# A change to a kernel

A Trainium2 kernel in Tile. Each change is traced through the code before it is run; then its result is given, and at the end why.

## The reference

~~~python
import numpy as np
def setup_inputs():
    batch, dim_i, dim_j, dim_k = 32, 256, 256, 128
    return {
        "x": np.random.randn(batch, dim_i).astype(np.float32),
        "y": np.random.randn(batch, dim_j).astype(np.float32),
        "weight": np.random.randn(dim_k, dim_i, dim_j).astype(np.float32),
    }
def reference(x: np.ndarray, y: np.ndarray, weight: np.ndarray) -> np.ndarray:
    return np.einsum('bi,bj,kij->bk', x, y, weight).astype(np.float32)
import numpy as _np_drawn
_drawn = setup_inputs
def setup_inputs():
    _np_drawn.random.seed(89404950)
    return _drawn()
~~~

## The kernel

This version passes the check below.

~~~python
from contextlib import ExitStack
import concourse.bass as bass
import concourse.tile as tile
from concourse import bass_utils, mybir
from concourse._compat import with_exitstack
from concourse.masks import make_identity
@with_exitstack
def kernel_body(
    ctx: ExitStack,
    tc: tile.TileContext,
    x: bass.AP,
    y: bass.AP,
    weight: bass.AP,
    out: bass.AP,
):
    nc = tc.nc
    P = 128
    f32 = mybir.dt.float32
    mult = mybir.AluOpType.mult
    add = mybir.AluOpType.add
    B, I = x.shape
    _, J = y.shape
    K, _, _ = weight.shape
    T = P // B
    IC = I // P
    G = K // T
    assert T * B == P and IC * P == I and G * T == K
    consts = ctx.enter_context(tc.tile_pool(name="consts", bufs=1))
    wpool = ctx.enter_context(tc.tile_pool(name="wpool", bufs=16))
    psx = ctx.enter_context(tc.tile_pool(name="psx", bufs=1, space=bass.MemoryType.PSUM))
    pso = ctx.enter_context(tc.tile_pool(name="pso", bufs=6, space=bass.MemoryType.PSUM))
    tmps = ctx.enter_context(tc.tile_pool(name="tmps", bufs=2))
    w_v = weight.rearrange("(t g) (p ic) j -> g p t (ic j)", t=T, ic=IC)
    x_sb = consts.tile([B, I], f32)
    nc.scalar.dma_start(out=x_sb, in_=x)
    y4 = consts.tile([P, J], f32)
    for t in range(T):
        nc.scalar.dma_start(out=y4[t * B:(t + 1) * B, :], in_=y)
    ident = consts.tile([B, B], f32)
    make_identity(nc, ident)
    xt_ps = psx.tile([P, IC, B], f32)
    for ic in range(IC):
        nc.tensor.transpose(out=xt_ps[:, ic, :], in_=x_sb[:, ic::IC], identity=ident)
    xT = consts.tile([P, IC, B], f32)
    nc.vector.tensor_copy(out=xT, in_=xt_ps)
    acc = consts.tile([P, G], f32)
    for g in range(G):
        wt = wpool.tile([P, T, IC, J], f32)
        pieces = [(0, T)] if g < G - 1 else [(0, 2), (2, 3), (3, 4)]
        for lo, hi in pieces:
            nc.sync.dma_start(
                out=wt[:, lo:hi, :, :].rearrange("p t ic j -> p t (ic j)"),
                in_=w_v[g][:, lo:hi, :],
            )
        ps = pso.tile([P, J], f32)
        for ic in range(IC):
            for t in range(T):
                nc.tensor.matmul(
                    out=ps[t * B:(t + 1) * B, :],
                    lhsT=xT[:, ic, :],
                    rhs=wt[:, t, ic, :],
                    start=(ic == 0), stop=(ic == IC - 1),
                )
        tmp = tmps.tile([P, J], f32)
        nc.vector.tensor_tensor_reduce(
            out=tmp, in0=ps, in1=y4, scale=1.0, scalar=0.0,
            op0=mult, op1=add, accum_out=acc[:, g:g + 1],
        )
    for t in range(T):
        eng = nc.sync if t % 2 == 0 else nc.scalar
        eng.dma_start(out=out[:, t * G:(t + 1) * G], in_=acc[t * B:(t + 1) * B, :])
_INS = ['x', 'y', 'weight']
_OUTS = [((32, 128), 'float32')]
def kernel(**inputs):
    import numpy as _np
    import concourse.bacc as _bacc
    import concourse.tile as _tile
    from concourse import mybir as _mybir
    from concourse.bass_utils import run_bass_kernel_spmd as _run
    nc = _bacc.Bacc("TRN2", target_bir_lowering=False, num_devices=1)
    arrays, args = {}, []
    for name in _INS:
        a = _np.ascontiguousarray(inputs[name])
        if a.dtype.kind in "iu":
            a = a.astype(_np.int64)
        arrays[f"in_{name}_dram"] = a
        args.append(nc.dram_tensor(f"in_{name}_dram", a.shape, _mybir.dt.from_np(a.dtype), kind="ExternalInput").ap())
    for i, (shape, dtype) in enumerate(_OUTS):
        dt = _mybir.dt.from_np(_np.dtype(dtype))
        args.append(nc.dram_tensor(f"out_{i}_dram", shape, dt, kind="ExternalOutput").ap())
    with _tile.TileContext(nc) as tc:
        kernel_body(tc, *args)
    r = _run(nc, [arrays], core_ids=[0])
    got = tuple(r.results[0][f"out_{i}_dram"] for i in range(len(_OUTS)))
    return got[0]
~~~

## The check

Each version is built for the chip and then run in the instruction-level simulator with its race detector on. The run must end, and the outputs must be finite and agree with the reference within bounds. A version can fail by a data race, a semaphore race, a deadlock, NaN or inf, wrong values, a read of memory that it has not written, or a refusal by the build. The simulator fills memory that was never written with NaN and refuses most reads of bytes that still belong to an earlier tile. Tile gives a tile its slot at its first write; tiles of one tag take their slots in the order in which the code first writes them, while other ready work may be reordered; a deadlock over slots is found when the kernel is built. The race detector takes semaphore waits and drains, with what follows from them, as order. Queue order serves between TensorE's matmuls and transposes, except in the row-tile case below; on another engine it does not order a compute instruction's write after an earlier compute instruction's read, whatever the distance. It also counts as data races, when nothing orders them, two engines on one PSUM bank and 32-partition quadrant, reads included; two matmuls from different row tiles of one tiling mode into one bank and quadrant; and two Pool instructions in which different Q7 cores both read or both write the same 16 partitions, the cores being counted from each operand's start partition. A wait on an engine's compute instruction covers its earlier compute instructions. Most reads of SBUF or PSUM bytes last written under another tensor's name are refused, padding included.

## Change 1, to the kernel above

~~~diff
--- before.py
+++ after.py
@@ -3,7 +3,9 @@
 import concourse.tile as tile
 from concourse import bass_utils, mybir
 from concourse._compat import with_exitstack
-from concourse.masks import make_identity
+UNITS = (8, 8, 6, 4, 3, 2, 1)
+LAST = ((0, 4), (4, 6), (6, 7), (7, 8))
+BANKS = 8
 @with_exitstack
 def kernel_body(
     ctx: ExitStack,
@@ -16,59 +18,191 @@
     nc = tc.nc
     P = 128
     f32 = mybir.dt.float32
+    bf16 = mybir.dt.bfloat16
     mult = mybir.AluOpType.mult
     add = mybir.AluOpType.add
     B, I = x.shape
     _, J = y.shape
     K, _, _ = weight.shape
-    T = P // B
-    IC = I // P
-    G = K // T
-    assert T * B == P and IC * P == I and G * T == K
-    consts = ctx.enter_context(tc.tile_pool(name="consts", bufs=1))
-    wpool = ctx.enter_context(tc.tile_pool(name="wpool", bufs=16))
-    psx = ctx.enter_context(tc.tile_pool(name="psx", bufs=1, space=bass.MemoryType.PSUM))
-    pso = ctx.enter_context(tc.tile_pool(name="pso", bufs=6, space=bass.MemoryType.PSUM))
-    tmps = ctx.enter_context(tc.tile_pool(name="tmps", bufs=2))
-    w_v = weight.rearrange("(t g) (p ic) j -> g p t (ic j)", t=T, ic=IC)
-    x_sb = consts.tile([B, I], f32)
-    nc.scalar.dma_start(out=x_sb, in_=x)
-    y4 = consts.tile([P, J], f32)
-    for t in range(T):
-        nc.scalar.dma_start(out=y4[t * B:(t + 1) * B, :], in_=y)
-    ident = consts.tile([B, B], f32)
-    make_identity(nc, ident)
-    xt_ps = psx.tile([P, IC, B], f32)
-    for ic in range(IC):
-        nc.tensor.transpose(out=xt_ps[:, ic, :], in_=x_sb[:, ic::IC], identity=ident)
-    xT = consts.tile([P, IC, B], f32)
-    nc.vector.tensor_copy(out=xT, in_=xt_ps)
-    acc = consts.tile([P, G], f32)
-    for g in range(G):
-        wt = wpool.tile([P, T, IC, J], f32)
-        pieces = [(0, T)] if g < G - 1 else [(0, 2), (2, 3), (3, 4)]
-        for lo, hi in pieces:
-            nc.sync.dma_start(
-                out=wt[:, lo:hi, :, :].rearrange("p t ic j -> p t (ic j)"),
-                in_=w_v[g][:, lo:hi, :],
+    KK = P // B
+    IP = P // KK
+    IC = I // IP
+    G = K // KK
+    Q = P // 32
+    assert KK * B == P and IP * KK == P and IC * IP == I and G * KK == K
+    assert sum(UNITS) == G and B == 32
+    sb = ctx.enter_context(tc.tile_pool(name="sb", bufs=1))
+    pp = ctx.enter_context(tc.tile_pool(name="pp", bufs=1, space=bass.MemoryType.PSUM))
+    w_v = weight.rearrange("(kk g) (ip ic) j -> g ip kk (ic j)", kk=KK, ic=IC)
+    w_sb = sb.tile([P, G, IC * J], bf16, name="w_sb")
+    w0 = sb.tile([P, IC * J], f32, name="w0")
+    x_sb = sb.tile([B, I], f32, name="x_sb")
+    y_sb = sb.tile([B, J], f32, name="y_sb")
+    ident = sb.tile([P, P], f32, name="ident")
+    mask = sb.tile([P, KK], f32, name="mask")
+    spread = sb.tile([B, B, KK], f32, name="spread")
+    x_rep = sb.tile([B, IC, IP, KK], f32, name="x_rep")
+    xt = sb.tile([P, IC, B], f32, name="xt")
+    xblk = sb.tile([P, IC, B, KK], bf16, name="xblk")
+    y4 = sb.tile([P, J], f32, name="y4")
+    tmp = sb.tile([P, G, J], bf16, name="tmp")
+    acc = sb.tile([P, G], f32, name="acc")
+    ps = pp.tile([P, BANKS, 2, J], f32, name="ps")
+    units, g = [], 0
+    for n in UNITS:
+        units.append([(h, min(2, g + n - h)) for h in range(g, g + n, 2)])
+        g += n
+    prods = [p for u in units for p in u]
+    sem_of = {}
+    for g0, n in prods[:-1]:
+        s = tc.alloc_semaphore(f"w{g0}")
+        for g in range(g0, g0 + n):
+            sem_of[g] = s
+    s_last = [tc.alloc_semaphore(f"wl{lo}") for lo, _ in LAST]
+    s_w0 = tc.alloc_semaphore("w0f")
+    s_x = tc.alloc_semaphore("x")
+    s_y = tc.alloc_semaphore("y")
+    s_out = tc.alloc_semaphore("out")
+    s_pool = tc.alloc_semaphore("pool")
+    s_act = tc.alloc_semaphore("act")
+    s_pe = tc.alloc_semaphore("pe")
+    s_dve = tc.alloc_semaphore("dve")
+    with tc.tile_critical():
+        def quarter(eng, q):
+            p0, p1 = q * P // 4, (q + 1) * P // 4
+            eng.dma_start(
+                out=w0[p0:p1, :], in_=w_v[0][p0 // KK:p1 // KK],
+            ).then_inc(s_w0, 16)
+        quarter(nc.sync, 0)
+        quarter(nc.scalar, 1)
+        quarter(nc.sync, 2)
+        quarter(nc.scalar, 3)
+        nc.scalar.dma_start(out=x_sb, in_=x).then_inc(s_x, 16)
+        nc.sync.dma_start(out=y_sb, in_=y).then_inc(s_y, 16)
+        def load(g):
+            if g < G - 1:
+                nc.gpsimd.dma_start(out=w_sb[:, g, :], in_=w_v[g]).then_inc(sem_of[g], 16)
+                return
+            for s, (lo, hi) in zip(s_last, LAST):
+                nc.gpsimd.dma_start(
+                    out=w_sb[:, g, lo * J:hi * J], in_=w_v[g][:, :, lo * J:hi * J],
+                ).then_inc(s, 16)
+        load(1)
+        load(2)
+        nc.gpsimd.memset(ident, 0.0).then_inc(s_pool, 1)
+        nc.gpsimd.affine_select(
+            out=ident, in_=ident, compare_op=mybir.AluOpType.not_equal, fill=1.0,
+            base=0, pattern=[[-1, P]], channel_multiplier=1,
+        )._wait_ge(s_pool, 1).then_inc(s_pool, 1)
+        for g in range(3, G):
+            load(g)
+        for h in range(2):
+            lo, hi = h * IC * J // 2, (h + 1) * IC * J // 2
+            c = nc.scalar.copy(out=w_sb[:, 0, lo:hi], in_=w0[:, lo:hi])
+            if h == 0:
+                c._wait_ge(s_w0, 64)
+            c.then_inc(s_act, 1)
+        v = nc.vector
+        n_dve = 0
+        def done(ins):
+            nonlocal n_dve
+            n_dve += 1
+            ins.then_inc(s_dve, 1)
+            return n_dve
+        x_cols = x_sb.rearrange("b (ip ic) -> b ic ip", ic=IC)
+        for ic in range(IC):
+            c = v.tensor_copy(
+                out=x_rep[:, ic, :, :],
+                in_=x_cols[:, ic, :].unsqueeze(2).to_broadcast([B, IP, KK]),
             )
-        ps = pso.tile([P, J], f32)
-        for ic in range(IC):
-            for t in range(T):
-                nc.tensor.matmul(
-                    out=ps[t * B:(t + 1) * B, :],
-                    lhsT=xT[:, ic, :],
-                    rhs=wt[:, t, ic, :],
-                    start=(ic == 0), stop=(ic == IC - 1),
-                )
-        tmp = tmps.tile([P, J], f32)
-        nc.vector.tensor_tensor_reduce(
-            out=tmp, in0=ps, in1=y4, scale=1.0, scalar=0.0,
-            op0=mult, op1=add, accum_out=acc[:, g:g + 1],
+            if ic == 0:
+                c._wait_ge(s_x, 16)
+            t_rep = done(c)
+        v.wait_ge(s_dve, t_rep)
+        for q in range(Q):
+            c = v.transpose(
+                out=xt[q * 32:(q + 1) * 32, :, :],
+                in_=x_rep[:, :, q * IP // Q:(q + 1) * IP // Q, :],
+            )
+            done(c)
+        c = v.tensor_copy(
+            out=spread, in_=ident[:B, :B].unsqueeze(2).to_broadcast([B, B, KK]),
         )
-    for t in range(T):
-        eng = nc.sync if t % 2 == 0 else nc.scalar
-        eng.dma_start(out=out[:, t * G:(t + 1) * G], in_=acc[t * B:(t + 1) * B, :])
+        c._wait_ge(s_pool, 2)
+        t_spread = done(c)
+        c = v.tensor_reduce(
+            out=mask, in_=ident.rearrange("p (ip kk) -> p kk ip", kk=KK),
+            axis=mybir.AxisListType.X, op=add,
+        )
+        v.wait_ge(s_dve, done(c))
+        for kk in range(KK):
+            c = v.tensor_scalar(
+                out=xblk[:, :, :, kk], in0=xt, scalar1=mask[:, kk:kk + 1],
+                scalar2=None, op0=mult,
+            )
+            t_x = done(c)
+        pe = nc.tensor
+        n_pe = 0
+        pe.wait_ge(s_y, 16)
+        pe.matmul(
+            out=ps[:, BANKS - 1, 0, :], lhsT=spread.rearrange("p b kk -> p (b kk)"),
+            rhs=y_sb, start=True, stop=True,
+        )._wait_ge(s_dve, t_spread).then_inc(s_pe, 1)
+        n_pe += 1
+        t_y = done(v.tensor_copy(out=y4, in_=ps[:, BANKS - 1, 0, :])._wait_ge(s_pe, n_pe))
+        v.wait_ge(s_dve, t_y)
+        def product(out, lhsT, rhs, ic, first, last, load):
+            return pe.add_instruction(mybir.InstMatmult(
+                name=nc.get_next_instruction_name(), engine=mybir.EngineType.PE,
+                ins=[pe.lower_ap(rhs), pe.lower_ap(lhsT)], outs=[pe.lower_ap(out)],
+                start_tensor_calc=first, stop_tensor_calc=last,
+                tile_size=(P, P), tile_position=(0, 0), ldweights=load,
+            ))
+        freed = {b: 0 for b in range(BANKS)}
+        freed[BANKS - 1] = t_y
+        bank, held = 0, None
+        seen = {s_dve.name: 0}
+        pe.wait_ge(s_dve, t_x)
+        at_dve = t_x
+        for u, unit in enumerate(units):
+            banks = [(bank + i) % BANKS for i in range(len(unit))]
+            bank += len(unit)
+            up = (len(units) - 1 - u) % 2 == 0
+            order = range(IC) if up else range(IC - 1, -1, -1)
+            for n_ic, ic in enumerate(order):
+                for b, (g, n) in zip(banks, unit):
+                    if n_ic == 0 and freed[b] > at_dve:
+                        pe.wait_ge(s_dve, freed[b])
+                        at_dve = freed[b]
+                    if n_ic == 0 and g == 0:
+                        pe.wait_ge(s_act, 2)
+                    c = product(
+                        ps[:, b, :n, :], xblk[:, ic, :, :].rearrange("p b kk -> p (b kk)"),
+                        w_sb[:, g:g + n, ic * J:(ic + 1) * J], ic,
+                        first=(n_ic == 0), last=(n_ic == IC - 1), load=(held != ic),
+                    )
+                    held = ic
+                    if g + n == G:
+                        for s, (lo, _) in zip(s_last, LAST):
+                            if lo == ic:
+                                c._wait_ge(s, 16)
+                    elif n_ic == 0:
+                        c._wait_ge(sem_of[g], 16 * (n - (g == 0)))
+                    if n_ic == IC - 1:
+                        c.then_inc(s_pe, 1)
+            for b, (g, n) in zip(banks, unit):
+                n_pe += 1
+                for h in range(n):
+                    c = v.tensor_tensor_reduce(
+                        out=tmp[:, g + h, :], in0=ps[:, b, h, :], in1=y4, scale=1.0, scalar=0.0,
+                        op0=mult, op1=add, accum_out=acc[:, g + h:g + h + 1],
+                    )
+                    if h == 0:
+                        c._wait_ge(s_pe, n_pe)
+                    freed[b] = done(c)
+        out_v = out.rearrange("b (kk g) -> b kk g", kk=KK)
+        nc.sync.dma_start(out=out_v, in_=acc)._wait_ge(s_dve, n_dve).then_inc(s_out, 16)
+        nc.sync.wait_ge(s_out, 16)
 _INS = ['x', 'y', 'weight']
 _OUTS = [((32, 128), 'float32')]
 def kernel(**inputs):
~~~

### Trace

1. The diff, hunk by hunk.
- Header: `make_identity` goes; `UNITS`, `LAST`, `BANKS = 8` arrive.
- Body, shapes: KK=4, IP=32, IC=8, G=32, Q=4. All pools are replaced by `sb` and `pp` with `bufs=1`. New tiles are `w_sb`, `w0`, `x_sb`, `y_sb`, `ident`, `mask`, `spread`, `x_rep`, `xt`, `xblk`, `y4`, `tmp`, `acc` and `ps` [128,8,2,256].
- Body, sync: everything sits in one `tile_critical` with hand semaphores `sem_of`, `s_last`, `s_w0`, `s_x`, `s_y`, `s_out`, `s_pool`, `s_act`, `s_pe`, `s_dve`.
- Body, compute: casting weight DMAs on GpSimd, a block-diagonal `xblk`, raw `InstMatmult` with an `ldweights` flag, and one output DMA through `out_v`.

2. Space. Per partition: `w_sb` 32×2048×2 = 128 KiB, `w0` 8, `x_sb` 1, `y_sb` 1, `ident` 0.5, `spread` 0.5, `x_rep` 4, `xt` 1, `xblk` 2, `y4` 1, `tmp` 16 KiB, `acc` and `mask` under 1 KiB. The total is about 164 KiB, below 208. `ps` is 8×2×256×4 = 16 KiB, exactly 8 banks, and `ps[:, b]` is one 2 KiB bank. A product writes at most 512 columns.

3. Layout and values. `w_v[g]` is [ip, kk, (ic j)], so partition p = 4·ip+kk holds k = 32·kk+g and i = 8·ip+ic.
- `x_rep[b, ic, ip, kk] = x[b, 8ip+ic]`. For quadrant q the input `x_rep[:, :, 8q:8q+8, :]` gives 32 columns per ic, and the 32×32 block transpose puts `xt[32q+4ip'+kk, ic, b]`, which matches p.
- `mask[p, kk]` sums `ident[p, 4ip+kk]` over ip, which is 1 when p%4 = kk.
- `xblk` column 4b+kk' is x masked to kk', so output partition 4b+kk' holds the sum for k = 32kk'+g.
- `spread[p, b, kk] = ident[p, b]`, so `y4[4b+kk] = y[b]`.
- `out_v[b, kk, g]` takes `acc[4b+kk, g]`. The indices agree throughout. Weights and x are now bf16; the printed lines do not give the bounds.

4. Do the weight waits match the increments? Products are (0,2),(2,2),…,(20,2) for units 0 to 2, (22,2),(24,2), then (26,2),(28,1), (29,2), and (31,1).
- `sem_of[0]` serves g=0 and 1, but only `load(1)` increments it. The wait is `16 * (n - (g == 0))` = 16, which matches.
- (2,2) waits 32 for two DMAs, the full count. (28,1) waits 16.
- `s_w0` gets four increments and the wait is 64.
- The last unit has u=6, so `up` is true and ic ascends. The waits at ic = 0, 4, 6, 7 precede the first reads of pieces (0,4), (4,6), (6,7), (7,8).
- `w_sb[:, 0]` is covered by `pe.wait_ge(s_act, 2)`. The second copy follows the first, which carried the `s_w0` wait on the same engine. Every wait can be met and each names a full count.

5. Pool. `affine_select` waits `s_pool >= 1` for the memset, and each core keeps its own 16 partitions. VectorE first reads `ident` under `_wait_ge(s_pool, 2)`; the `tensor_reduce` comes after it on the same engine. Casting DMAs are issued from GpSimd, the queue on which the Trainium skill, "DMA: Bandwidth & Descriptors", allows a cast.

6. VectorE prologue, `s_dve` counts. The `x_rep` copies are 1 to 8, followed by `v.wait_ge(s_dve, 8)`. Transposes are 9 to 12, `spread` is 13, `mask` is 14 with a wait for 14. That wait covers `xt` and `mask` before the four `tensor_scalar` ops, 15 to 18, so `t_x` = 18. These write disjoint kk elements. `xt` and `mask` both start at partition 0. The `y4` copy is 19, waits `s_pe >= 1`, and `v.wait_ge(s_dve, 19)` orders it before the reads of `y4`.

7. Does the y matmul see its inputs? `pe.wait_ge(s_y, 16)` and `_wait_ge(s_dve, 13)` cover `y_sb` and `spread`. Both operands are fp32 with K=32. It writes bank 7 with a 32-row tile; the later writer of bank 7 is ordered through the chain matmul, `s_pe` 1, copy 19, `freed[7]`.

8. Bank rotation.
- Unit 0 uses banks 0–3 and needs no wait (`freed` 0). Its reduces are 20–27, so freed = 21, 23, 25, 27, with `s_pe` waits 2 to 5.
- Unit 1 uses banks 4–7. Bank 7 has 19 > 18, so TensorE waits for 19. Its reduces are 28–35, so freed[4..7] = 29, 31, 33, 35.
- Unit 2 uses banks 0, 1, 2 and waits for 21, 23, 25. Its reduces are 36–41.
- Unit 3 uses banks 3, 4 and waits for 27, 29. Unit 4 uses banks 5, 6 and waits for 31, 33.
- Unit 5 uses bank 7 and waits for 35. Unit 6 uses bank 0 and waits for 37.

Each `s_pe` increment sits on the last matmul of its bank, in the same order as `n_pe` counts. VectorE reads bank b while TensorE writes only other banks. Each bank holds one accumulation group, with `first` at `n_ic == 0`. No wait points at later work, so there is no cycle.

9. Are the held weights right when `load` is false? `held` starts as None, so the first product loads ic=0 after the y matmul. Directions by u are up, down, up, down, up, down, up. Unit 0 ends at ic 7 and unit 1 begins at 7; unit 1 ends at 0 and unit 2 begins at 0, and so on. No other TensorE matmul or transpose falls between products, so the array holds `xblk[:, ic]` whenever `held == ic`. The handling of `ldweights` inside `InstMatmult` is not printed.

10. Reduces and output. Each reduce writes its own `tmp[:, g+h, :]` and its own `acc` column, so no write follows a read of the same bytes. One tensor input is in PSUM, and only `y4` is in SBUF. The reduce total is 32, so `n_dve` = 51. The store waits for 51, which covers every `acc` column, and `nc.sync.wait_ge(s_out, 16)` closes the run. Does the bf16 `out=tmp` spoil the sum? `accum_out` is fp32 `acc`; the builder's check on this is not printed.

11. Removed blocks took Tile's automatic waits with them. Steps 4 to 10 find a hand wait for each cross-engine read: `x_sb`, `y_sb`, `w0`, `ident`, `spread`, `xblk`, `w_sb`, `ps`, `acc`.

12. Weighing. No printed line gives a race, an unmet wait or a wrong index. The riskiest new access is TensorE's rewrite of a PSUM bank that VectorE was reading, closed by `pe.wait_ge(s_dve, freed[b])`. What remains open is the bf16 rounding against unprinted bounds, and builder checks on the raw matmul and the bf16 `tmp`. The forecast is a pass.

Verdict before the run: it passes the check (chance of passing: 66 in 100).

### Result

The version passed the check.

## Why change 1 passed

A near version failed with a data race:

~~~text
RaceCondition: Single-core race (core 0)
WRITE(tmp_72) without proper synchronization with prior op WRITE(tmp_72) which is DVE instruction #20, but this WRITE is only synchronized with DVE instructions through #19.
Prior Instruction I-181 : DVE TENSOR_TENSOR_REDUCE wait:S[pe]>=2 out=[dt.float32@tmp_72_set:[[256, 128], [1, 256]], dt.float32@acc_73_set:[[32, 128], [1, 1]]] in=[dt.float32@ps_74_set:[[4096, 128], [1, 256]], dt.float32@y4_71_set:[[256, 128], [1, 256]], 0, 1] isa_opcode=174 verify=True op_name=TENSOR_TENSOR_REDUCE rd1_en=True subdim=0 shape=CustomDveShape.TTSS imm2=0.0 row=1 perf_max=0 stateful=False 
[cut]
~~~

From that version to this one:

~~~diff
--- before.py
+++ after.py
@@ -46,5 +46,5 @@
     xblk = sb.tile([P, IC, B, KK], bf16, name="xblk")
     y4 = sb.tile([P, J], f32, name="y4")
-    tmp = sb.tile([P, J], f32, name="tmp")
+    tmp = sb.tile([P, G, J], bf16, name="tmp")
     acc = sb.tile([P, G], f32, name="acc")
     ps = pp.tile([P, BANKS, 2, J], f32, name="ps")
@@ -195,5 +195,5 @@
                 for h in range(n):
                     c = v.tensor_tensor_reduce(
-                        out=tmp, in0=ps[:, b, h, :], in1=y4, scale=1.0, scalar=0.0,
+                        out=tmp[:, g + h, :], in0=ps[:, b, h, :], in1=y4, scale=1.0, scalar=0.0,
                         op0=mult, op1=add, accum_out=acc[:, g + h:g + h + 1],
                     )
~~~

The change moves the whole body into `tile_critical`, so beyond TensorE's queue order, which the check accepts, the only order is what the hand semaphores give. In the starting kernel `tmp` came from the `tmps` pool outside any critical section, and Tile generated the waits between its writers.

The weakest place is the scratch output of the 32 reduces. The first reduce of a bank carries `c._wait_ge(s_pe, n_pe)`; the second (`h == 1`) carries no wait, and VectorE's last wait on its own count is `v.wait_ge(s_dve, t_y)`, with `t_y` = 19.

The near version wrote `out=tmp` into one [P, J] tile every time. Its message names the prior op as the reduce with `wait:S[pe]>=2`, "DVE instruction #20", and says the later write is synchronized only "through #19". The later write is cut from the message; it is likely the `h == 1` reduce, count 21. The deciding rule comes from the message: VectorE queue order did not order two writes of the same bytes.

This version writes `out=tmp[:, g + h, :]` into `[P, G, J]`, so g + h = 0 to 31 gives each reduce its own bytes and no wait is needed. In bf16 the tile takes 32×256×2 = 16 KiB per partition. Whether the shared `tmp`, which nothing reads, would harm a chip is not run.

The trace in hindsight. Step 10 decided it: "Each reduce writes its own `tmp[:, g+h, :]`". It named the hazard as a write after a read; the near version's message shows a write after a write, which the same slice removes. Step 6's count of 19 matches "through #19".

Step 11 overstates: no step from 4 to 10 names the wait for `x_sb`, and the one for `xblk` is only implied. The code has both, in `c._wait_ge(s_x, 16)` and `pe.wait_ge(s_dve, t_x)`, so its conclusion stands.

Steps 9 and 10 rested on unprinted builder behaviour (`ldweights` in `InstMatmult`, bf16 `out=tmp`), step 3 on unprinted bounds, and on an assumed form of `v.transpose` over the ic dimension. The pass settles these for the build and the simulator only: both were accepted, and bf16 rounding stays within bounds.

To carry over. When a loop moves from Tile pools into `tile_critical`, check every output of each repeated VectorE instruction, unread scratch outputs included: each trip needs its own bytes, or a wait that covers the previous writer or an explicit drain after it.
